# A change to a kernel

A Trainium2 kernel in raw Bass. Each change is traced through the code before it is run; then its result is given, and at the end why.

## The inputs

From the reference program:

~~~python
D_MODEL = 1024
BATCH = 1
SEQ = 512
DEPTH = 1
DEC_BATCH = 1
DEC_SEQ = 1024
PAST_LEN = 128
HEAD_DIM = 64
HQ_A = 8
HKV_A = 2
H_B = 8
D_MIX = (HQ_A + H_B) * HEAD_DIM
SPLITS = (HQ_A * HEAD_DIM,
          HQ_A * HEAD_DIM + HKV_A * HEAD_DIM,
          HQ_A * HEAD_DIM + 2 * HKV_A * HEAD_DIM,
          HQ_A * HEAD_DIM + 2 * HKV_A * HEAD_DIM + H_B * HEAD_DIM,
          HQ_A * HEAD_DIM + 2 * HKV_A * HEAD_DIM + 2 * H_B * HEAD_DIM)
D_IN = HQ_A * HEAD_DIM + 2 * HKV_A * HEAD_DIM + 3 * H_B * HEAD_DIM
WINDOW = 128
BLK = 128
ROPE_THETA = 500000.0
ROT_DIM = HEAD_DIM // 4
GRID_W = 64
NA_ROWS = 8
NA_COLS = 16
NA_QROWS = 2
N_COLBLK = GRID_W // NA_COLS
KEY_COLS = 2 * NA_COLS
N_EXPERTS = 16
CAP_FACTOR = 2
D_EXPERT = 2 * D_MODEL
RMS_EPS = 1e-6
NEG_INF = -1e30
kernel_name = "hymba_window_natten_ec_moe_encoder"
_drawn_inputs = setup_inputs
def setup_inputs(seed: int = 0) -> dict:
    key = jax.random.key(seed)
    ks = jax.random.split(key, 16)
    f32 = jnp.float32
    nrm = lambda k, shape, s: jax.random.normal(k, shape, f32) * s
    return {
        "x_prompt": nrm(ks[0], (BATCH, SEQ, D_MODEL), 1.0),
        "x_sample": nrm(ks[1], (DEC_BATCH, DEC_SEQ, D_MODEL), 1.0),
        "g_attn": 1.0 + nrm(ks[2], (DEPTH, D_MODEL), 0.01),
        "w_in": nrm(ks[3], (DEPTH, D_MODEL, D_IN), D_MODEL ** -0.5),
        "g_out_a": 1.0 + nrm(ks[4], (DEPTH, HQ_A * HEAD_DIM), 0.01),
        "g_out_b": 1.0 + nrm(ks[5], (DEPTH, H_B * HEAD_DIM), 0.01),
        "sink_a": nrm(ks[6], (DEPTH, HQ_A), 0.5),
        "rpb_b": nrm(ks[7], (DEPTH, H_B, 2 * NA_ROWS - 1, 2 * NA_COLS - 1), 0.1),
        "w_out": nrm(ks[8], (DEPTH, D_MIX, D_MODEL), D_MIX ** -0.5),
        "g_ffn": 1.0 + nrm(ks[9], (DEPTH, D_MODEL), 0.01),
        "w_router": nrm(ks[10], (DEPTH, D_MODEL, N_EXPERTS), D_MODEL ** -0.5),
        "w_gate": nrm(ks[11], (DEPTH, N_EXPERTS, D_MODEL, D_EXPERT), D_MODEL ** -0.5),
        "w_up": nrm(ks[12], (DEPTH, N_EXPERTS, D_MODEL, D_EXPERT), D_MODEL ** -0.5),
        "w_down": nrm(ks[13], (DEPTH, N_EXPERTS, D_EXPERT, D_MODEL), D_EXPERT ** -0.5),
        "g_final": 1.0 + nrm(ks[14], (D_MODEL,), 0.01),
    }
def setup_inputs(seed=0):
    import zlib
    import numpy as np
    out = dict(_drawn_inputs(seed))
    spreads = {}
    factors = {'g_attn': 3.62,
     'g_out_a': 7.271,
     'g_out_b': 17.638,
     'sink_a': 64.0,
     'g_ffn': 6.211,
     'g_final': 32.886}
    for name, (base, spread) in spreads.items():
        noise = np.random.default_rng([zlib.crc32(name.encode()), seed]).standard_normal(out[name].shape)
        drawn = base * np.exp(spread * noise) if base else spread * noise
        out[name] = __import__('jax').numpy.asarray(drawn.astype(out[name].dtype))
    for name, factor in factors.items():
        out[name] = (out[name] * factor).astype(out[name].dtype)
    return out
~~~

## The kernel

This version passes the check below. Parts that the changes do not touch are left out, as marked.

~~~python
import numpy as np
from contextlib import ExitStack
import concourse.bass as bass
from concourse import mybir
F32 = mybir.dt.float32
F32R = mybir.dt.float32r
BF16 = mybir.dt.bfloat16
U32 = mybir.dt.uint32
ACT = mybir.ActivationFunctionType
ALU = mybir.AluOpType
AX = mybir.AxisListType
P = 128
D = 1024
DT = D // P
S_TOK, P_TOK = 1024, 512
# ... lines 16 to 18 left out
GROUP = 512
G_TILES = GROUP // P
GROUPS = TOK // GROUP
HD = 64
ROT_HALF = 8
GRID_W = 64
KEY_ROWS = 8
QA, KA, VA, QB, KB = 4, 1, 1, 4, 4
ROTATED = QA + KA
FIRST_QB = ROTATED + VA
# ... lines 29 to 31 left out
CHUNKS = TURNED + VB
# ... lines 33 to 35 left out
SCALE = float(HD) ** -0.5
NEG = -1e30
EXPERTS = 16
DF = 2048
FT = DF // P
S_CAP, P_CAP = 2 * S_TOK // EXPERTS, 2 * P_TOK // EXPERTS
CAP = S_CAP + P_CAP
SEGMENTS = 4
SEG_AT = 32
SEG_ROWS = SEG_AT * (SEGMENTS - 1) + EXPERTS
PROMPT_AT = 2 * SEG_AT
S_SEG, P_SEG = S_TOK // 2, P_TOK // 2
# ... lines 48 to 50 left out
    def at(self, rows, chunk, first, n):
        if first < S_TOK:
            return self.sample[rows, chunk, first:first + n]
        return self.prompt[rows, chunk, first - S_TOK:first - S_TOK + n]
# ... lines 55 to 57 left out
    def tiles(self, first, n):
        if first < S_TILES:
            return self.sample[:, first:first + n, :]
        return self.prompt[:, first - S_TILES:first - S_TILES + n, :]
class Heads:
    def __init__(self, q, k, v, flipped, x1_hi, x1_lo, w_halves, near_stored):
        self.q, self.k, self.v, self.flipped = q, k, v, flipped
# ... lines 65 to 68 left out
        self.ident, self.eps, self.band, self.sink, self.gain_out = ident, eps, band, sink, gain_out
# ... lines 70 to 76 left out
        self.m_hi, self.m_lo = sb("ld_m_hi", [P, DT, P], F32R)[:], sb("ld_m_lo", [P, DT, P], F32R)[:]
# ... lines 78 to 83 left out
        rows = keep.q.prompt[:].rearrange("p (a b) c -> p a (b c)", b=2)
        self.x, self.h = [rows[:, i, :] for i in range(2)], [rows[:, 2 + i, :] for i in range(2)]
        sums = keep.k.prompt[:, 0:4, :].rearrange("p (a b) c -> p a (b c)", b=2)
# ... lines 87 to 90 left out
        self.normed, self.turned = sem("ld_normed"), sem("ld_turned")
        self.hi_m, self.lo_m, self.hi_w, self.lo_w = (sem(f"ld_{n}") for n in ("hi_m", "lo_m", "hi_w", "lo_w"))
        self.stored = [sem(f"ld_stored{i}") for i in range(O_SLOTS)]
    def store(self, sp, d, b, bi):
        slot = bi % O_SLOTS
# ... lines 96 to 101 left out
ROW_HALF = [slice(k * P // 2, (k + 1) * P // 2) for k in range(2)]
def by_block(turned):
    return turned[:].rearrange("p (j c) -> p j c", j=DT)
# ... lines 105 to 109 left out
    for last in both_halves:
# ... lines 111 to 113 left out
        self.rows, self.best, self.at, self.lists, self.gates, self.index = rows, best, at, lists, gates, index
        self.steps = steps
def buffers(nc, ctx):
    def sb(name, shape, dt=F32):
        return ctx.enter_context(nc.sbuf_tensor(name, shape, dt))
    def ps(name, shape, dt=F32):
        return ctx.enter_context(nc.psum_tensor(name, shape, dt))
    def sem(name):
        return ctx.enter_context(nc.semaphore(name))
# ... lines 123 to 148 left out
def project(nc, d, keep, shared):
    ctx = ExitStack()
    with ctx:
        sb, ps, sem = buffers(nc, ctx)
        W_SLOTS, AHEAD, OUTS, PAIR = 3, 2, 4, 2
# ... lines 154 to 157 left out
        ident, eps = shared.ident, shared.eps
# ... lines 159 to 171 left out
        raw = sb("pj_raw", [P, 2, GROUP])
        turned = sb("pj_turned", [P, GROUP])
        near = sb("pj_near", [P, G_TILES, NEAR_WIDTH])
        out_ps = [ps(f"pj_out{i}", [P, 512]) for i in range(OUTS)]
# ... lines 176 to 192 left out
        scaled = sem("pj_scaled")
# ... lines 194 to 199 left out
        N = GROUPS * CHUNKS
# ... lines 201 to 215 left out
        def rows(t):
# ... lines 217 to 277 left out
        def _(act):
            def split(i):
                act.wait_ge(w_in[i % W_SLOTS], 16 * (i // W_SLOTS + 1))
                if i >= W_SLOTS:
                    act.wait_ge(chunk_done, i - W_SLOTS + 1)
                act.activation(w_hi[:, i % W_SLOTS, :, :].rearrange("p j c -> p (j c)"),
                               w[:, i % W_SLOTS, :], ACT.Copy).then_inc(hi_w, 1)
# ... lines 285 to 291 left out
            def take_root(g):
                tiles = slice(g * G_TILES, (g + 1) * G_TILES)
                act.wait_ge(squared, root_with(g) - 1)
                act.activation(rt[:, tiles], ss[:, tiles], ACT.Sqrt, bias=eps[:, 0:1],
                               scale=1.0 / D).then_inc(squared, 1)
            def high(g, j):
# ... lines 298 to 300 left out
                act.activation(x_hi[g][:, j, :], xr[:, j, :], ACT.Copy,
                               scale=gain[:, j:j + 1]).then_inc(hi_x, 1)
# ... lines 303 to 317 left out
            for i in range(N + 1):
                if 0 < i:
                    g, q = divmod(i - 1, CHUNKS)
                    if q < RAWS:
# ... lines 322 to 324 left out
                        act.activation(raw[:, q % 2, :], out_of(g, q)[:], ACT.Copy,
                                       scale=SCALE if q < QA else 1.0).then_inc(taken, 1)
                    elif q == CHUNKS - 1:
# ... lines 328 to 330 left out
                        for k, t in enumerate(LAST_ORDER):
# ... lines 332 to 336 left out
                            act.activation(near[:, t, :], near_ps[t][:], ACT.Copy,
                                           scale=rs[:, tile:tile + 1]).then_inc(near_taken, 1)
# ... lines 339 to 349 left out
        def _(dve):
            def split(i):
                dve.wait_ge(hi_w, i + 1)
                dve.tensor_tensor(w_lo[:, i % W_SLOTS, :, :].rearrange("p j c -> p (j c)"),
                                  w[:, i % W_SLOTS, :],
                                  w_hi[:, i % W_SLOTS, :, :].rearrange("p j c -> p (j c)").bitcast(F32),
                                  ALU.subtract).then_inc(lo_w, 1)
            def invert(g):
                tiles = slice(g * G_TILES, (g + 1) * G_TILES)
                dve.wait_ge(squared, root_with(g))
                inverse_root(dve, refined, g * REFINE, ss[:, tiles], rt[:, tiles],
                             [tmp[:, i, :] for i in range(3)], rs[:, tiles], 1.0 / D)
                if g:
                    dve.wait_ge(turned_back, rs_turned_with(g - 1))
                dve.tensor_copy(rs_wide[:], rs[:, tiles].unsqueeze(2).broadcast_to([P, G_TILES, P])).then_inc(widened, 1)
            def spread(g):
# ... lines 366 to 369 left out
                dve.tensor_tensor(cos[:], cos[:], rs_row[:], ALU.mult).then_inc(spread_out, 1)
                dve.tensor_tensor(sin[:], sin[:], rs_row[:], ALU.mult).then_inc(spread_out, 1)
# ... lines 372 to 377 left out
            def rotate(g, q):
# ... lines 379 to 381 left out
                dve.stream_shuffle(turned[:], mine, TURN).then_inc(rotated, 1)
                dve.wait_ge(rotated, 3 * r + 1)
                dve.tensor_tensor(turned[:], turned[:], sin[:], ALU.mult).then_inc(rotated, 1)
                dve.tensor_tensor(mine, mine, cos[:], ALU.mult).then_inc(rotated, 1)
                dve.wait_ge(rotated, 3 * r + 3)
                dst = (keep.q.at(slice(0, P), q, g * GROUP, GROUP) if q < QA
                       else keep.k.at(slice(0, P), 0, g * GROUP, GROUP))
                dve.tensor_tensor(dst, mine, turned[:], ALU.add).then_inc(again_done, 1)
                dve.wait_ge(again_done, r + 1)
            def scale_out(g, q):
                t0, src = g * GROUP, out_of(g, q)[:]
                dve.wait_ge(chunk_done, g * CHUNKS + q + 1)
                if q < FIRST_KB:
                    dst = keep.q.at(slice(0, P), QA + q - FIRST_QB, t0, GROUP)
                    dve.tensor_tensor(dst.rearrange("p (s r c) -> p r s c", s=STRIPS, r=Q_ROWS),
                                      src.rearrange("p (r s c) -> p r s c", s=STRIPS, r=Q_ROWS),
                                      rs_row[:].rearrange("p (r s c) -> p r s c", s=STRIPS, r=Q_ROWS),
                                      ALU.mult).then_inc(scaled, 1)
                else:
                    dve.scalar_tensor_tensor(out=keep.k.at(slice(0, P), KA + q - FIRST_KB, t0, GROUP), in0=src,
                                             scalar=SCALE, in1=rs_row[:], op0=ALU.mult,
                                             op1=ALU.mult).then_inc(scaled, 1)
# ... lines 404 to 411 left out
            for i in range(N + 2):
# ... lines 413 to 425 left out
                if q == ROTATED and g < GROUPS:
                    tiles = slice(g * G_TILES, (g + 1) * G_TILES)
                    dve.wait_ge(turned_back, v_turned_with(g))
                    dve.tensor_tensor(keep.v.tiles(g * G_TILES, G_TILES), v_ps[:].rearrange("p (t c) -> p t c", t=G_TILES),
                                      rs[:, tiles].unsqueeze(2).broadcast_to([P, G_TILES, P]), ALU.mult).then_inc(v_copied, 1)
# ... lines 431 to 437 left out
        def _(pe):
# ... lines 439 to 456 left out
            for i in range(N + 1):
                g, n = divmod(i, CHUNKS)
                if i < N:
                    pe.wait_ge(lo_w, i + 1)
                    s = i % W_SLOTS
                    if n < TURNED:
                        before = g * TURNED + n - OUTS
                        if before >= 0:
# ... lines 465 to 467 left out
                            else:
                                pe.wait_ge(scaled, bg * SCALED + bn - RAWS + 1)
# ... lines 470 to 492 left out
                if q == ROTATED:
# ... lines 494 to 497 left out
                    for t in range(G_TILES):
                        c = slice(t * P, (t + 1) * P)
                        last = nc.tensor.transpose(v_ps[:, c], raw[:, ROTATED % 2, c], ident[:])
                    last.then_inc(turned_back, 1)
WINDOW_KEYS = 3 * P
FLIPS = 6
O_SLOTS = 4
PAIRS = 4
STRIPS, Q_ROWS, Q_COLS, K_COLS = 4, 8, 16, 32
KEY_COL = [0, 8, 24, 40]
STRIP_COLS = [24, K_COLS, K_COLS, 24]
BIAS_STRIPS = [0, 1, 3]
NEAR_KEYS = 12 * K_COLS
V_ROWS = P // K_COLS
NEAR_ROWS = [(0, 0, 12), (8, 4, 12), (0, 0, 8)]
GRID_H = [16, 16, 8]
V_TILES = [(0, V_ROWS * i) for i in range(4)] + [(S_TOK, V_ROWS * i) for i in range(2)]
class Window:
    def __init__(self, tile, first_key, keys, mask_at):
        self.window = True
        self.tile, self.first_key, self.keys, self.mask_at = tile, first_key, keys, mask_at
        self.tiles, self.tile_keys = keys // P, P
class Near:
    def __init__(self, number, kind, strip):
        self.window = False
        self.number, self.kind, self.strip = number, kind, strip
        self.group = 0 if kind < 2 else S_TOK
        self.q_row, self.k_row, self.rows = NEAR_ROWS[kind]
        self.cols = STRIP_COLS[strip]
        self.keys = self.rows * self.cols
        self.tiles, self.tile_keys = self.rows // V_ROWS, V_ROWS * self.cols
        self.v_tiles = [V_TILES.index((self.group, self.k_row + V_ROWS * i)) for i in range(self.tiles)]
def attention_blocks():
    window = []
    for first, tiles in ((0, S_TILES), (S_TILES, TILES - S_TILES)):
        for b in range(tiles):
            lo, hi = max(b - 1, 0), min(b + 1, tiles - 1)
            window.append(Window(first + b, first + lo, (hi - lo + 1) * P, (lo - b + 1) * P))
    near = [Near(3 * strip + kind, kind, strip) for strip in range(STRIPS) for kind in range(3)]
    lead = 2
    turns = [b for pair in zip(window[lead:], near) for b in pair]
    return window[:lead] + turns + near[len(window) - lead:]
def attend(nc, d, keep, shared, lead):
    ctx = ExitStack()
    with ctx:
        sb, ps, sem = buffers(nc, ctx)
        blocks = attention_blocks()
        units = [(b, pair, bi) for bi, b in enumerate(blocks) for pair in range(PAIRS)]
        N = len(units)
        sample = [bi for bi, b in enumerate(blocks) if (b.first_key < S_TILES if b.window else b.kind < 2)]
        SAMPLE_DONE = sample[-1]
# ... lines 549 to 555 stand in the diff
        raw = sb("at_raw", [P, 2 * PAIRS, NEAR_KEYS + 1])
        probs = sb("at_probs", [P, PROBS, NEAR_KEYS + 1])
        flipped = keep.flipped
        o, stored = lead.out, lead.stored
# ... lines 560 to 579 stand in the diff
        added = sem("at_added")
        exped = sem("at_exped")
        inverted = sem("at_inverted")
        flipped_ps = sem("at_flipped_ps")
        copied = [sem("at_copied_act"), sem("at_copied_dve")]
        v_in = [sem(f"at_v_in{i}") for i in range(2)]
        weighed = sem("at_weighed")
        o_copied = sem("at_o_copied")
        o_turned = sem("at_o_turned")
        scaled = sem("at_scaled")
        block = ctx.enter_context(nc.Block())
        @block.sync
        def _(sp):
            def load_bias(n):
                b = blocks[near_start[n] // PAIRS]
                slot, strip = n % BIASES, BIAS_STRIPS.index(1 if b.strip == 2 else b.strip)
                sp.dma_start(bias[:, slot, :, 0:b.keys],
                             d["near_bias"][b.kind, strip][:, :, 0:b.keys]).then_inc(bias_in[slot], 16)
            def load_values(n):
                strip, i = divmod(n, len(V_TILES))
                first = V_TILES[i][0] // GRID_W + V_TILES[i][1]
                cols = STRIP_COLS[strip]
                rows = d["v_grid"][first:first + V_ROWS, KEY_COL[strip]:KEY_COL[strip] + cols, :]
                sp.dma_start(v_near[0:V_ROWS * cols, n % V_SLOTS, :], rows).then_inc(v_in[strip % 2], 16)
            load_bias(0)
            sp.wait_ge(keep.near_stored, 16 * TILES)
            for n in range(len(V_TILES)):
                load_values(n)
            for n in range(1, BIASES):
                load_bias(n)
            values = len(V_TILES)
            for bi, b in enumerate(blocks):
                sp.wait_ge(scaled, PAIRS * (bi + 1))
                if bi + 1 < len(blocks):
                    lead.store(sp, d, b, bi)
                if not b.window:
                    if b.number + BIASES < len(near_start):
                        load_bias(b.number + BIASES)
                done = len(V_TILES) * sum(x.kind == 2 for x in blocks[:bi + 1] if not x.window)
                for n in range(values, min(values + 2, V_SLOTS + done, len(V_TILES) * STRIPS)):
                    load_values(n)
                    values = n + 1
                if bi == FIRST_TILES:
                    for i in range(O_SLOTS):
                        sp.wait_ge(stored[i], 16 * ((bi - i) // O_SLOTS + 1))
                    for t in range(2):
                        sp.dma_start(lead.o[t], d["o"][t]).then_inc(lead.o_in[t], 16)
                if bi in (WINDOWS_DONE, SAMPLE_DONE):
                    for j in range(QA) if bi == WINDOWS_DONE else range(QA, DT):
                        sp.dma_start(lead.w[:, j, :], d["w_out"][j]).then_inc(lead.w_in[j], 16)
        @block.scalar
        def _(act):
            def split(j):
# ... lines 633 to 664 stand in the diff
            dve.tensor_scalar(neg_sink[:], sink[:], -1.0, None, ALU.mult).then_inc(negated, 1)
# ... lines 666 to 720 stand in the diff
        @block.tensor
        def _(pe):
# ... lines 723 to 796 stand in the diff
LISTED = 8 * (EARLY + P_ROUNDS)
CLOSING = 2
SAMPLE_ROWS, ALL_ROWS, PROMPT_ROWS = (
    (slice(0, SEG_AT + EXPERTS), S_SEG), (slice(0, SEG_ROWS), S_SEG), (slice(PROMPT_AT, SEG_ROWS), P_SEG))
def take_best(dve, route, lists, r):
    found, placed, dropped = route.steps
    (part, width), c = lists, slice(8 * r, 8 * r + 8)
    rows, other = (route.rows[part, i, 0:width] for i in (r % 2, 1 - r % 2))
    if r:
        dve.wait_ge(dropped, r)
    dve.max(route.best[part, c], rows).then_inc(found, 1)
    dve.wait_ge(found, r + 1)
    dve.max_index(route.at[part, c], route.best[part, c], rows).then_inc(placed, 1)
    if r + 1 == EARLY + P_ROUNDS:
        return
    if r + 1 == S_ROUNDS:
        part, width = PROMPT_ROWS
        rows, other = (route.rows[part, i, 0:width] for i in (r % 2, 1 - r % 2))
    dve.match_replace(other, route.best[part, c], rows, -2.0).then_inc(dropped, 1)
ROUTER_COLS = 32
ROUTER_PARTS = P // ROUTER_COLS
LOGITS = slice(P, P + EXPERTS)
def mix(nc, d, route, shared, lead):
    ctx = ExitStack()
    with ctx:
        sb, ps, sem = buffers(nc, ctx)
        HALF, FIRST = D // 2, Lead.FIRST
        w, rest = lead.w, DT - Lead.EARLY_HI
        w_hi_rest = sb("mx_w_hi", [P, rest, D], F32R)
        w_hi, w_lo = lead.w_hi + [w_hi_rest[:, j, :] for j in range(rest)], lead.w_lo
        w_router = sb("mx_w_router", [P, DT, ROUTER_COLS])
        gather_parts = sb("mx_gather_parts", [P, EXPERTS])
        parts = sb("mx_parts", [P, P])
        gain_out, ident, eps = shared.gain_out, shared.ident, shared.eps
        gain_router = sb("mx_gain_router", [P, DT])
        gain_ffn = sb("mx_gain_ffn", [P, D])
        o, x, x2, h, merged = lead.o, lead.x, lead.x2, lead.h, lead.merged
        m_hi = [lead.m_hi, sb("mx_m_hi", [P, DT, P], F32R)]
        m_lo = [lead.m_lo, sb("mx_m_lo", [P, DT, P], F32R)]
        ht = sb("mx_ht", [P, DT, P])
        junk = sb("mx_junk", [P, D], BF16)
        lead_cols, later = slice(0, 2 * FIRST), slice(2 * FIRST, 2 * FIRST + 2)
        ss1, rt1, rs1 = (x[:, later] for x in (lead.ss, lead.rt, lead.rs))
        ss2, rt2, rs2 = (sb(f"mx_{n}2", [P, 1]) for n in ("ss", "rt", "rs"))
        tmp1, tmp2 = lead.tmp, sb("mx_tmp2", [P, 3, 1])
        neg_raw, neg_top, e_sum, e_inv, table = (
            sb(f"mx_{n}", [P, 1]) for n in ("neg_raw", "neg_top", "e_sum", "e_inv", "table"))
        e_aff, aff = sb("mx_e_aff", [P, EXPERTS]), sb("mx_aff", [P, 2, EXPERTS])
        bank = [ps(f"mx_ps{i}", [P, 512]) for i in range(8)]
# ... lines 846 to 852 left out
        turned1, turned2 = lead.turned, sem("mx_turned2")
        hi_m, lo_m = lead.hi_m, lead.lo_m
# ... lines 855 to 860 left out
        topped, exped, inverted, aff_made = (sem(f"mx_{n}") for n in ("topped", "exped", "inverted", "aff_made"))
# ... lines 862 to 870 left out
        def _(sp):
# ... lines 872 to 888 left out
            for i in range(O_SLOTS):
                sp.wait_ge(lead.stored[i], 16 * (2 * TILES // O_SLOTS))
# ... lines 891 to 901 left out
        def _(pool):
            pool.memset(route.rows[:], -2.0).then_inc(ready, 1)
# ... lines 904 to 912 left out
        def _(act):
            squares = 0
            def square(src, dst):
                nonlocal squares
                act.wait_ge(squared, squares)
                act.activation(junk[:, 0:src.shape[-1]], src, ACT.Square, accum_out=dst).then_inc(squared, 1)
                squares += 1
            def take_root2():
                act.wait_ge(squared, squares)
                act.activation(rt2[:], ss2[:], ACT.Sqrt, bias=eps[:], scale=1.0 / D).then_inc(root2, 1)
            def copy_ht(t):
                for k in range(2):
# ... lines 925 to 927 left out
                    act.activation(ht[:, :, ROW_HALF[k]], by_block(bank[6 + k]), ACT.Copy).then_inc(ht_copied, 1)
            def split(j):
                act.wait_ge(w_in[j], 16)
                act.activation(w_hi[j], w[:, j, :], ACT.Copy, scale=gain_out[:, j:j + 1]).then_inc(hi_w, 1)
# ... lines 932 to 935 left out
            def take_root1(cols):
                act.wait_ge(squared, squares)
                act.activation(lead.rt[:, cols], lead.ss[:, cols], ACT.Sqrt, bias=eps[:],
                               scale=1.0 / HALF).then_inc(root1, 1)
            def raise_m(n):
                for k in range(2):
# ... lines 942 to 944 left out
                    act.activation(m_hi[n % 2][:, :, ROW_HALF[k]], by_block(bank[k]), ACT.Copy).then_inc(hi_m, 1)
# ... lines 946 to 954 left out
            for s in range(1, TILES + 1):
# ... lines 956 to 963 left out
                if n < TILES:
                    act.wait_ge(refined, refined_with(n))
                    act.wait_ge(turned1, 2 * n)
                    for k in range(2):
                        c = slice(k * HALF, (k + 1) * HALF)
                        act.activation(merged[:, c], o[n % 2][:, c], ACT.Copy,
                                       scale=rs1[:, k:k + 1]).then_inc(normed1, 1)
# ... lines 971 to 973 left out
                if 0 <= t:
# ... lines 975 to 979 left out
                    act.activation(parts[:], bank[6][:, 0:P], ACT.Copy).then_inc(parts_copied, 1)
                    act.activation(table[:], eps[:], ACT.Exp)
                    act.wait_ge(topped, 2 * (t + 1))
                    act.activation(e_aff[:], bank[6][:, LOGITS], ACT.Exp, bias=neg_top[:], scale=rs2[:],
                                   accum_out=e_sum[:]).then_inc(exped, 1)
                if 0 <= t:
# ... lines 986 to 989 left out
                    act.activation(route.rows[row:row + EXPERTS, first, col:col + P], bank[7][0:EXPERTS, 0:P],
                                   ACT.Copy).then_inc(rowed, 1)
        @block.vector
        def _(dve):
# ... lines 994 to 1002 left out
            def split(j):
                dve.wait_ge(hi_w, j + 1)
                dve.scalar_tensor_tensor(out=w_lo[j], in0=w[:, j, :], scalar=gain_out[:, j:j + 1],
                                         in1=w_hi[j].bitcast(F32), op0=ALU.mult,
                                         op1=ALU.subtract).then_inc(lo_w, 1)
            def lower(n):
                for k in range(2):
                    dve.wait_ge(hi_m, 2 * n + k + 1)
                    dve.tensor_tensor(m_lo[n % 2][:, :, ROW_HALF[k]], by_block(bank[k]),
                                      m_hi[n % 2][:, :, ROW_HALF[k]].bitcast(F32), ALU.subtract).then_inc(lo_m, 1)
# ... lines 1013 to 1097 left out
        def _(pe):
# ... lines 1099 to 1121 left out
            def both(s, tiles):
# ... lines 1123 to 1137 left out
            for s in range(TILES + 1):
# ... lines 1139 to 1157 left out
                if 0 <= t:
# ... lines 1159 to 1161 left out
                    for j in range(DT):
                        g = j % ROUTER_PARTS * ROUTER_COLS
                        last = nc.tensor.matmul(bank[6][g:g + ROUTER_COLS, 0:P], w_router[:, j, :], ht[:, j, :],
                                                start=j < ROUTER_PARTS, stop=j >= DT - ROUTER_PARTS,
                                                tile_position=(0, g))
# ... lines 1167 to 1186 left out
        self.listed, self.turned, self.taken = sem("ch_listed"), sem("ch_turned"), sem("ch_taken")
        self.compared, self.moved, self.done = sem("ch_compared"), sem("ch_moved"), sem("ch_done")
        self.prepared = sem("ch_prepared")
        self.second, self.mine, self.span, self.bank = second, mine, span, bank
# ... lines 1191 to 1198 left out
def list_sample(act, route, ch):
    act.wait_ge(route.steps[1], S_ROUNDS)
    for h in range(2):
        best, at, lists, base = best_of(route, False, h)
# ... lines 1203 to 1206 left out
        best, at, lists, base = best_of(route, True, h)
# ... lines 1208 to 1219 left out
    turned = ch.bank[:, 0:2 * SEG_ROWS].rearrange("p (l s e) -> p l s e", l=2, e=EXPERTS)
# ... lines 1221 to 1238 left out
        last = nc.tensor.transpose(ch.bank[:, i * SEG_ROWS:(i + 1) * SEG_ROWS], route.lists[:, i, :],
                                   ident[0:SEG_ROWS, 0:SEG_ROWS])
# ... lines 1241 to 1256 left out
def experts(nc, d, route, shared):
    ctx = ExitStack()
    with ctx:
        sb, ps, sem = buffers(nc, ctx)
        SLOTS, AHEAD = 4, 3
# ... lines 1262 to 1264 left out
        ident, eps = shared.ident, shared.eps
# ... lines 1266 to 1447 left out
        P_LOW, S_LOW = CAP, CAP + P_CAP
# ... lines 1449 to 1452 left out
        X_ROWS = [slice(i * P_CAP, (i + 1) * P_CAP) for i in range(FILLS)]
# ... lines 1454 to 1465 left out
            def split(n0, c):
                act.wait_ge(w_in[c % SLOTS], n0 * (16 // SLOTS) + 16 * (c // SLOTS + 1))
                act.activation(w_hi[:, c % SLOTS, :], w[:, c % SLOTS, :], ACT.Copy).then_inc(hi_w, 1)
# ... lines 1469 to 1558 left out
            def split(n0, c):
                dve.wait_ge(hi_w, n0 + c + 1)
                dve.tensor_tensor(w_lo[:, c % SLOTS, :], w[:, c % SLOTS, :], w_hi[:, c % SLOTS, :].bitcast(F32),
                                  ALU.subtract).then_inc(lo_w, 1)
# ... lines 1563 to 1688 left out
            def fill(n):
                both = ident[:].bitcast(BF16)
                for _ in range(n):
                    nc.tensor.matmul(up_ps[:, 0, 0:2 * P], both[:, 0:P], both, start=True, stop=True)
# ... lines 1693 to 1780 left out
            rows=sb("rows", [P, 2, S_SEG]),
# ... lines 1782 to 1788 left out
        ident, eps = sb("ident", [P, P]), sb("eps", [P, 1])
# ... lines 1790 to 1792 left out
                ident, eps, sb("band", [P, WINDOW_KEYS]), sb("sink", [P, 2 * PAIRS]), sb("gain_out", [P, DT]),
# ... lines 1794 to 1817 left out
    span = lambda a, n=P: list(range(a, a + n))
# ... lines 1819 to 1823 left out
    q0, k0, _ = NEAR_ROWS[kind]
    q, k = np.arange(P)[:, None], np.arange(NEAR_KEYS)[None, :]
    cols = STRIP_COLS[strip]
# ... lines 1827 to 1852 left out
    turned, near = columns()
# ... lines 1854 to 1856 left out
    bias = []
    for kind in range(len(NEAR_ROWS)):
        for strip in BIAS_STRIPS:
# ... lines 1860 to 1898 left out
~~~

## The check

Each version is built for the chip and then run in the instruction-level simulator with its race detector on. The run must end, and the outputs must be finite and agree with the reference within bounds. A version can fail by a data race, a semaphore race, a deadlock, NaN or inf, wrong values, a read of memory that it has not written, or a refusal by the build. The simulator fills memory that was never written with NaN and refuses most reads of bytes that still belong to an earlier tile.

## Change 1, to the kernel above

~~~diff
--- before.py
+++ after.py
@@ -549,7 +549,7 @@
         WINDOWS_DONE = [bi for bi in sample if blocks[bi].window][-1]
         FIRST_TILES = [bi for bi, b in enumerate(blocks) if not b.window and b.kind == 0][-1]
         near_start = {b.number: PAIRS * bi for bi, b in enumerate(blocks) if not b.window}
-        PROBS, STATS, BIASES, V_SLOTS, SCORES = 4, 8, 3, 2 * len(V_TILES), 3
+        PROBS, STATS, BIASES, V_SLOTS, SCORES = 6, 8, 3, 2 * len(V_TILES) - 1, 4
         bias = sb("at_bias", [P, BIASES, 2 * PAIRS, NEAR_KEYS])
         ident, band, sink = shared.ident, shared.band, shared.sink
         neg_sink = sb("at_neg_sink", [P, 2 * PAIRS])
@@ -560,20 +560,21 @@
         o_turn = sb("at_o_turn", [P, 2, P])
         neg_top, sums, rden = (sb(f"at_{n}", [P, STATS, 2]) for n in ("neg_top", "sums", "rden"))
         v_near = sb("at_v_near", [P, V_SLOTS, PAIRS * P])
-        score = [ps(f"at_score{i}", [P, 512]) for i in range(SCORES)]
-        flip_ps = [ps(f"at_flip{i}", [P, 512]) for i in range(2)]
-        mixed_ps = ps("at_mixed", [P, 512])
-        out_ps = ps("at_out", [P, 2, 512])
-        lead_ps = score[0:2]
+        score_ps = ps("at_score", [P, SCORES, 512])
+        score = [score_ps[:, i, :] for i in range(SCORES)]
+        flip_ps = ps("at_flip", [P, 2, 512])
+        mixed_ps = [ps(f"at_mixed{i}", [P, 512]) for i in range(2)]
+        out_ps = [score_ps[:, 2 * i:2 * i + 2, WINDOW_KEYS:WINDOW_KEYS + HD] for i in range(2)]
+        lead_ps = [flip_ps[:, i, :] for i in range(2)]
+        LAG = 6
         ROWS = [slice(i * HD, (i + 1) * HD) for i in range(2)]
-        FLIP, WEIGH, OUT, STEPS = 2, 4, 4, N + 4
         def flip_to(v, i):
             tiles = units[v][0].tiles
             both = flipped[0:units[v][0].tile_keys, 2 * v % FLIPS:2 * v % FLIPS + 2, 0:tiles * P]
             return both.rearrange("p h (c q) -> p h c q", q=P)[:, :, :, i * HD:(i + 1) * HD]
         def flip_from(v, i):
             tiles = units[v][0].tiles
-            return flip_ps[i][0:units[v][0].tile_keys, 0:2 * tiles * HD].rearrange("p (h c q) -> p h c q", h=2, q=HD)
+            return flip_ps[0:units[v][0].tile_keys, i, 0:2 * tiles * HD].rearrange("p (h c q) -> p h c q", h=2, q=HD)
         bias_in = [sem(f"at_bias_in{i}") for i in range(BIASES)]
         negated = sem("at_negated")
         scored = sem("at_scored")
@@ -633,32 +634,48 @@
                 act.wait_ge(lead.w_in[j], 16)
                 act.activation(lead.w_hi[j], lead.w[:, j, :], ACT.Copy,
                                scale=shared.gain_out[:, j:j + 1]).then_inc(lead.hi_w, 1)
-            for u in range(STEPS):
-                if 0 <= u - FLIP < N:
-                    v = u - FLIP
-                    act.wait_ge(flipped_ps, 2 * v + 1)
-                    if 2 * v >= FLIPS:
-                        act.wait_ge(weighed, v - FLIPS // 2 + 1)
-                    act.activation(flip_to(v, 0), flip_from(v, 0), ACT.Copy).then_inc(copied[0], 1)
-                if u < N:
-                    b, r = units[u][0], u % STATS
-                    if u >= PROBS // 2:
-                        act.wait_ge(flipped_ps, 2 * (u - PROBS // 2) + 2)
-                    pair, n = units[u][1], b.keys + b.window
-                    for h in range(2):
-                        act.wait_ge(added, 2 * u + h + 1)
-                        act.activation(probs[:, (2 * u + h) % PROBS, 0:n],
-                                       raw[:, 2 * pair + h, NEAR_KEYS - b.keys:NEAR_KEYS - b.keys + n],
-                                       ACT.Exp, bias=neg_top[:, r, h:h + 1], scale=-1.0,
-                                       accum_out=sums[:, r, h:h + 1]).then_inc(exped, 1)
-                if u == N - 1:
+            def copy_flips(v):
+                act.wait_ge(flipped_ps, 2 * v + 1)
+                if 2 * v >= FLIPS:
+                    act.wait_ge(weighed, v - FLIPS // 2 + 1)
+                act.activation(flip_to(v, 0), flip_from(v, 0), ACT.Copy).then_inc(copied[0], 1)
+            def copy_mixed(v):
+                act.wait_ge(weighed, v + 1)
+                if v >= 2:
+                    act.wait_ge(o_turned, v - 1)
+                act.activation(o_turn[:, v % 2, :], mixed_ps[v % 2][:, 0:P], ACT.Copy).then_inc(o_copied, 1)
+            def exponential(u, h):
+                b, r = units[u][0], u % STATS
+                if u >= PROBS // 2:
+                    act.wait_ge(flipped_ps, 2 * (u - PROBS // 2) + 2)
+                pair, n = units[u][1], b.keys + b.window
+                act.wait_ge(added, 2 * u + h + 1)
+                act.activation(probs[:, (2 * u + h) % PROBS, 0:n],
+                               raw[:, 2 * pair + h, NEAR_KEYS - b.keys:NEAR_KEYS - b.keys + n],
+                               ACT.Exp, bias=neg_top[:, r, h:h + 1], scale=-1.0,
+                               accum_out=sums[:, r, h:h + 1]).then_inc(exped, 1)
+            for a in range(0, N + 6, 2):
+                if 0 <= a - 3 < N:
+                    copy_flips(a - 3)
+                if 0 <= a - 1 < N:
+                    exponential(a - 1, 0)
+                if 0 <= a - 5 < N:
+                    copy_mixed(a - 5)
+                if 0 <= a - 1 < N:
+                    exponential(a - 1, 1)
+                if 0 <= a - 4 < N:
+                    copy_mixed(a - 4)
+                if 0 <= a - 2 < N:
+                    copy_flips(a - 2)
+                if a < N:
+                    exponential(a, 0)
+                    exponential(a, 1)
+                if a == N:
                     split(0)
-                if u == N + 1:
-                    for k in range(2):
-                        act.wait_ge(lead.turned, k + 1)
-                        act.activation(lead.m_hi[:, :, ROW_HALF[k]], by_block(lead_ps[k]), ACT.Copy).then_inc(lead.hi_m, 1)
-                if u == N + 2:
-                    split(1)
+            for k in range(2):
+                act.wait_ge(lead.turned, k + 1)
+                act.activation(lead.m_hi[:, :, ROW_HALF[k]], by_block(lead_ps[k]), ACT.Copy).then_inc(lead.hi_m, 1)
+            split(1)
         @block.vector
         def _(dve):
             dve.wait_ge(shared.later_in, 48)
@@ -666,55 +683,67 @@
             dve.wait_ge(negated, 1)
             dve.tensor_copy(raw[:, :, NEAR_KEYS:], neg_sink[:].unsqueeze(2)).then_inc(negated, 1)
             dve.wait_ge(negated, 2)
-            for u in range(STEPS):
-                v = u - WEIGH + 1
-                if 0 <= v < N:
-                    dve.wait_ge(weighed, v + 1)
-                    if v >= 2:
-                        dve.wait_ge(o_turned, v - 1)
-                    dve.tensor_copy(o_turn[:, v % 2, :], mixed_ps[:, 0:P]).then_inc(o_copied, 1)
-                if u < N:
-                    b, pair, bi = units[u]
-                    r = u % STATS
-                    if not b.window and pair == 0:
-                        dve.wait_ge(bias_in[b.number % BIASES], 16 * (b.number // BIASES + 1))
-                    for h in range(2):
-                        dve.wait_ge(scored, 2 * u + h + 1)
-                        if b.window:
-                            add = band[:, b.mask_at:b.mask_at + b.keys]
-                            above = neg_sink[:, 2 * pair + h:2 * pair + h + 1]
-                        else:
-                            add = bias[:, b.number % BIASES, 2 * pair + h, 0:b.keys]
-                            above = 3.0e38
-                        dve.tensor_tensor_reduce(out=raw[:, 2 * pair + h, NEAR_KEYS - b.keys:NEAR_KEYS],
-                                                 in0=score[(2 * u + h) % SCORES][:, 0:b.keys], in1=add, scale=-1.0, scalar=above,
-                                                 op0=ALU.add, op1=ALU.min,
-                                                 accum_out=neg_top[:, r, h:h + 1]).then_inc(added, 1)
-                if 0 <= u - FLIP < N:
-                    v, r = u - FLIP, (u - FLIP) % STATS
-                    dve.wait_ge(exped, 2 * v + 2)
-                    dve.reciprocal(rden[:, r, :], sums[:, r, :]).then_inc(inverted, 1)
-                    dve.wait_ge(flipped_ps, 2 * v + 2)
-                    if 2 * v >= FLIPS:
-                        dve.wait_ge(weighed, v - FLIPS // 2 + 1)
-                    dve.tensor_copy(flip_to(v, 1), flip_from(v, 1)).then_inc(copied[1], 1)
-                if u >= OUT:
-                    v, r = u - OUT, (u - OUT) % STATS
-                    b, pair, bi = units[v]
-                    dve.wait_ge(o_turned, v + 1)
-                    dve.wait_ge(inverted, v + 1)
-                    if pair == 0 and bi >= O_SLOTS:
-                        dve.wait_ge(stored[bi % O_SLOTS], 16 * (bi // O_SLOTS))
-                    if b.window:
-                        dst = o[:, bi % O_SLOTS, :].rearrange("p (h c e) -> p h c e", h=2, c=PAIRS)[:, :, pair, :]
-                    else:
-                        dst = o[:, bi % O_SLOTS, pair * P:(pair + 1) * P].rearrange("p (h e) -> p h e", h=2)
-                    own = out_ps[:, :, 0:HD]
-                    dve.tensor_tensor(dst, own,
-                                      rden[:, r, :].unsqueeze(2).broadcast_to([P, 2, HD]),
-                                      ALU.mult).then_inc(scaled, 1)
-                if u >= N + 2:
-                    k = u - (N + 2)
+            def bound(u, h):
+                b, pair, bi = units[u]
+                r = u % STATS
+                if not b.window and pair == 0 and h == 0:
+                    dve.wait_ge(bias_in[b.number % BIASES], 16 * (b.number // BIASES + 1))
+                dve.wait_ge(scored, 2 * u + h + 1)
+                if u >= LAG:
+                    dve.wait_ge(o_turned, u - LAG + 1)
+                if b.window:
+                    add = band[:, b.mask_at:b.mask_at + b.keys]
+                    above = neg_sink[:, 2 * pair + h:2 * pair + h + 1]
+                else:
+                    add = bias[:, b.number % BIASES, 2 * pair + h, 0:b.keys]
+                    above = 3.0e38
+                dve.tensor_tensor_reduce(out=raw[:, 2 * pair + h, NEAR_KEYS - b.keys:NEAR_KEYS],
+                                         in0=score[(2 * u + h) % SCORES][:, 0:b.keys], in1=add, scale=-1.0, scalar=above,
+                                         op0=ALU.add, op1=ALU.min,
+                                         accum_out=neg_top[:, r, h:h + 1]).then_inc(added, 1)
+            def invert(v):
+                r = v % STATS
+                dve.wait_ge(exped, 2 * v + 2)
+                dve.reciprocal(rden[:, r, :], sums[:, r, :]).then_inc(inverted, 1)
+            def copy_flips(v):
+                dve.wait_ge(flipped_ps, 2 * v + 2)
+                if 2 * v >= FLIPS:
+                    dve.wait_ge(weighed, v - FLIPS // 2 + 1)
+                dve.tensor_copy(flip_to(v, 1), flip_from(v, 1)).then_inc(copied[1], 1)
+            def share(v):
+                r = v % STATS
+                b, pair, bi = units[v]
+                dve.wait_ge(o_turned, v + 1)
+                dve.wait_ge(inverted, v + 1)
+                if pair == 0 and bi >= O_SLOTS:
+                    dve.wait_ge(stored[bi % O_SLOTS], 16 * (bi // O_SLOTS))
+                if b.window:
+                    dst = o[:, bi % O_SLOTS, :].rearrange("p (h c e) -> p h c e", h=2, c=PAIRS)[:, :, pair, :]
+                else:
+                    dst = o[:, bi % O_SLOTS, pair * P:(pair + 1) * P].rearrange("p (h e) -> p h e", h=2)
+                dve.tensor_tensor(dst, out_ps[v % 2], rden[:, r, :].unsqueeze(2).broadcast_to([P, 2, HD]),
+                                  ALU.mult).then_inc(scaled, 1)
+            for a in range(0, N + 8, 2):
+                if 0 <= a - 3 < N:
+                    copy_flips(a - 3)
+                if 0 <= a - 4 < N:
+                    invert(a - 4)
+                if a < N:
+                    bound(a, 0)
+                    bound(a, 1)
+                if 0 <= a - 6 < N:
+                    share(a - 6)
+                if 0 <= a - 2 < N:
+                    copy_flips(a - 2)
+                if 0 <= a - 3 < N:
+                    invert(a - 3)
+                if a + 1 < N:
+                    bound(a + 1, 0)
+                    bound(a + 1, 1)
+                if 0 <= a - 5 < N:
+                    share(a - 5)
+                if a >= N + 4:
+                    k = (a - N - 4) // 2
                     dve.wait_ge(lead.hi_m, k + 1)
                     dve.tensor_tensor(lead.m_lo[:, :, ROW_HALF[k]], by_block(lead_ps[k]),
                                       lead.m_hi[:, :, ROW_HALF[k]].bitcast(F32), ALU.subtract).then_inc(lead.lo_m, 1)
@@ -723,74 +752,83 @@
             def fill(n):
                 both = ident[:].bitcast(BF16)
                 for _ in range(n):
-                    nc.tensor.matmul(score[2][:, 0:2 * P], both[:, 0:P], both, start=True, stop=True)
-            for u in range(STEPS):
-                if u < N:
-                    b, pair, bi = units[u]
+                    nc.tensor.matmul(mixed_ps[0][:, 0:2 * P], both[:, 0:P], both, start=True, stop=True)
+            def scores(u):
+                b, pair, bi = units[u]
+                for h in range(2):
+                    if 2 * u + h >= SCORES:
+                        pe.wait_ge(added, 2 * u + h - SCORES + 1)
+                    if u >= LAG + 2:
+                        pe.wait_ge(scaled, u - LAG - 1)
+                    rows = slice(h * HD, (h + 1) * HD)
+                    if b.window:
+                        q = keep.q.at(rows, pair, b.tile * P, P)
+                        k = keep.k.at(rows, 0, b.first_key * P, b.keys)
+                    else:
+                        q0 = b.kind * GROUP + b.strip * P
+                        q = keep.q.at(rows, QA + pair, q0, P)
+                        k_rows = keep.k.at(rows, KA + pair, b.group + b.k_row * GRID_W, b.rows * GRID_W)
+                        k = k_rows.rearrange("p (r c) -> p r c", c=GRID_W)[:, :, KEY_COL[b.strip]:KEY_COL[b.strip] + b.cols]
+                    nc.tensor.matmul(score[(2 * u + h) % SCORES][:, 0:b.keys], q, k, start=True, stop=True).then_inc(scored, 1)
+            def flips(v):
+                tiles, span = units[v][0].tiles, units[v][0].tile_keys
+                for i in range(2):
+                    if v >= 1:
+                        pe.wait_ge(copied[i], v)
+                for h in range(2):
+                    pe.wait_ge(exped, 2 * v + h + 1)
+                    for c in range(tiles):
+                        turned = [nc.tensor.transpose(
+                            flip_ps[0:span, i, (h * tiles + c) * HD:(h * tiles + c + 1) * HD],
+                            probs[ROWS[i], (2 * v + h) % PROBS, c * span:(c + 1) * span], ident[ROWS[i], ROWS[i]])
+                            for i in range(2)]
+                for last in turned:
+                    last.then_inc(flipped_ps, 1)
+            def turn_mixed(v):
+                pe.wait_ge(o_copied, v + 1)
+                if v + LAG >= N:
+                    pe.wait_ge(added, min(2 * (v + LAG - 1), 2 * N))
+                    pe.wait_ge(scaled, v - 1)
+                turned = [nc.tensor.transpose(out_ps[v % 2][:, h, :], o_turn[ROWS[h], v % 2, :],
+                                              ident[ROWS[h], ROWS[h]]) for h in range(2)]
+                turned[1].then_inc(o_turned, 1)
+            def weigh(v):
+                b, pair, bi = units[v]
+                if not b.window and pair == 0:
+                    pe.wait_ge(v_in[b.strip % 2], 16 * len(V_TILES) * (b.strip // 2 + 1))
+                if v >= 2:
+                    pe.wait_ge(o_copied, v - 1)
+                for h in range(2):
+                    pe.wait_ge(copied[h], v + 1)
+                tiles, span = b.tiles, b.tile_keys
+                for i in range(tiles):
                     for h in range(2):
-                        if 2 * u + h >= SCORES:
-                            pe.wait_ge(added, 2 * u + h - SCORES + 1)
-                        rows = slice(h * HD, (h + 1) * HD)
                         if b.window:
-                            q = keep.q.at(rows, pair, b.tile * P, P)
-                            k = keep.k.at(rows, 0, b.first_key * P, b.keys)
+                            values = keep.v.tiles(b.first_key + i, 1)[:, 0, h * HD:(h + 1) * HD]
                         else:
-                            q0 = b.kind * GROUP + b.strip * P
-                            q = keep.q.at(rows, QA + pair, q0, P)
-                            k_rows = keep.k.at(rows, KA + pair, b.group + b.k_row * GRID_W, b.rows * GRID_W)
-                            k = k_rows.rearrange("p (r c) -> p r c", c=GRID_W)[:, :, KEY_COL[b.strip]:KEY_COL[b.strip] + b.cols]
-                        nc.tensor.matmul(score[(2 * u + h) % SCORES][:, 0:b.keys], q, k, start=True, stop=True).then_inc(scored, 1)
-                if 0 <= u - FLIP < N:
-                    v = u - FLIP
-                    tiles, span = units[v][0].tiles, units[v][0].tile_keys
-                    for i in range(2):
-                        if v >= 1:
-                            pe.wait_ge(copied[i], v)
-                    for h in range(2):
-                        pe.wait_ge(exped, 2 * v + h + 1)
-                        for c in range(tiles):
-                            turned = [nc.tensor.transpose(
-                                flip_ps[i][0:span, (h * tiles + c) * HD:(h * tiles + c + 1) * HD],
-                                probs[ROWS[i], (2 * v + h) % PROBS, c * span:(c + 1) * span], ident[ROWS[i], ROWS[i]])
-                                for i in range(2)]
-                    for last in turned:
-                        last.then_inc(flipped_ps, 1)
-                if u >= OUT:
-                    v = u - OUT
-                    pe.wait_ge(o_copied, v + 1)
-                    if v >= 1:
-                        pe.wait_ge(scaled, v)
-                    turned = [nc.tensor.transpose(out_ps[:, h, 0:HD], o_turn[ROWS[h], v % 2, :],
-                                                  ident[ROWS[h], ROWS[h]]) for h in range(2)]
-                    turned[1].then_inc(o_turned, 1)
-                for v in (u - WEIGH + 1,):
+                            slot = (len(V_TILES) * b.strip + b.v_tiles[i]) % V_SLOTS
+                            values = v_near[0:span, slot, pair * P + h * HD:pair * P + (h + 1) * HD]
+                        last = nc.tensor.matmul(mixed_ps[v % 2][h * HD:(h + 1) * HD, 0:P], values,
+                                                flipped[0:span, (2 * v + h) % FLIPS, i * P:(i + 1) * P],
+                                                start=i == 0, stop=i == tiles - 1, tile_position=(0, h * HD))
+                last.then_inc(weighed, 1)
+            for a in range(0, N + 8, 2):
+                for u in (a - 1, a):
+                    if 0 <= u < N:
+                        scores(u)
+                    if 0 <= u - LAG < N:
+                        turn_mixed(u - LAG)
+                if 0 <= a - 3 < N:
+                    flips(a - 3)
+                for v in (a - 5, a - 4):
                     if 0 <= v < N:
-                        b, pair, bi = units[v]
-                        if not b.window and pair == 0:
-                            pe.wait_ge(v_in[b.strip % 2], 16 * len(V_TILES) * (b.strip // 2 + 1))
-                        if v >= 1:
-                            pe.wait_ge(o_copied, v)
-                        for h in range(2):
-                            pe.wait_ge(copied[h], v + 1)
-                        tiles, span = b.tiles, b.tile_keys
-                        for i in range(tiles):
-                            for h in range(2):
-                                if b.window:
-                                    values = keep.v.tiles(b.first_key + i, 1)[:, 0, h * HD:(h + 1) * HD]
-                                else:
-                                    slot = (len(V_TILES) * b.strip + b.v_tiles[i]) % V_SLOTS
-                                    values = v_near[0:span, slot, pair * P + h * HD:pair * P + (h + 1) * HD]
-                                last = nc.tensor.matmul(mixed_ps[h * HD:(h + 1) * HD, 0:P], values,
-                                                        flipped[0:span, (2 * v + h) % FLIPS, i * P:(i + 1) * P],
-                                                        start=i == 0, stop=i == tiles - 1, tile_position=(0, h * HD))
-                        last.then_inc(weighed, 1)
-                if u == N:
-                    pe.wait_ge(added, 2 * N)
-                if u >= N:
-                    fill(3 if u < STEPS - 1 else 8)
-                if u == N:
+                        weigh(v)
+                if 0 <= a - 2 < N:
+                    flips(a - 2)
+                if a == N + 4:
                     pe.wait_ge(lead.o_in[0], 16)
                     turn_rows(nc, lead_ps, lead.o[0], ident, lead.turned)
+            fill(8)
 S_ROUNDS, P_ROUNDS = S_CAP // 8, P_CAP // 8
 EARLY_ROUNDS = {S_TILES + 1: (1, 1, 1), S_TILES + 2: (1, 1, 1), S_TILES + 3: (1, 1, 1), S_TILES + 4: (1, 1, 0)}
 EARLY = sum(sum(n) for n in EARLY_ROUNDS.values())
~~~

### Trace

1. The hunks, in order.
   - Constants: PROBS 4→6, V_SLOTS 12→11, SCORES 3→4.
   - PSUM: one `score_ps` of four banks; `flip_ps` as one two-bank tensor; `mixed_ps` two banks; `out_ps[i]` becomes columns 384:448 of score banks 2i, 2i+1; `lead_ps` becomes the flip banks; LAG=6.
   - ACT: loop over pairs of units; it takes over the mixed copy.
   - DVE: loop over pairs; `bound` waits on `o_turned`.
   - PE: loop over pairs; `scores` waits on `scaled`, `turn_mixed` lags six units, `fill` writes `mixed_ps[0]`.

2. Sizes. There are 12 window and 12 near blocks of four pairs, so N=96, which is even. PSUM: 4+2+2=8 banks, where the old form had 3+2+1+2=8. Scores take at most 3·128=384 or 12·32=384 columns, so 384:448 never overlaps them, and each matmul stays inside one 2 KiB bank. SBUF: probs grows by 2·385·4=3080 B and v_near shrinks by 512·4=2048 B, a net +1032 B per partition. The other buffers are left out, so no total can be formed.

3. Can PE and DVE meet in a score bank? The Trainium skill's PSUM page says two engines in one bank and quadrant collide even on disjoint columns, so bytes are not enough. Unit u uses banks 2(u%2)+h, and `turn_mixed(u-6)` uses the same pair.
   - `scores(u)` waits `added` for bound(u-2,h) and, from u=8, `scaled >= u-7`, which is share(u-8). Both earlier readers of the pair are finished.
   - `turn_mixed(u-6)` follows on PE. The next reader is bound(u), held by `dve.wait_ge(o_turned, u - LAG + 1)`, that is u-5, so it starts after that transpose.
   - share(u-6) waits the same `o_turned`; the next PE write to the pair is `scores(u+2)`, which waits `scaled >= u-5`.
   - u=6: scores(6) waits added 10, so bound(4) is finished, and no share has happened yet. u=8: scaled 1.
   
   The line on `o_turned` in `bound` closes the middle of the run.

4. The tail has no scores to carry the waits. `turn_mixed(90)`: added ≥ min(190,192)=190, so bound(94) is over; scaled ≥ 89, so share(88) is over. `turn_mixed(91)`: added ≥ 192, scaled ≥ 90. `turn_mixed(95)`: scaled ≥ 94, so share(93) is over. Parities match each time; no overlap.

5. Row tiles. Scores from rows h go to a bank of parity h; the mixed transposes from ROWS[h] go to bank 2i+h; flips from ROWS[i] go to flip bank i. Two row tiles do not share a bank in these. `weigh` gives its two heads different column tiles, in disjoint quadrants.

6. Is `raw` overwritten before exp reads it? bound(u+4) reuses the row of bound(u). On DVE, bound(a) follows `invert(a - 4)`, which waits `exped >= 2(a-4)+2`; bound(a+1) follows `invert(a - 3)`. So the old exponent has been taken in both cases. The same waits cover `neg_top` at distance eight. `sums` of u-8 is read by an invert before bound(u), whose `added` the exponent needs; `rden[v%8]` was used by share(v-8), before bound(v) on DVE, whose `added` exponential(v) needs, and invert(v) waits `exped >= 2v+2`.

7. `probs`, six slots: exponential(u) waits `flipped_ps >= 2(u-3)+2`, and slot 2u+h was last 2(u-3)+h. `flipped`: both copies wait weighed ≥ v-2, which is weigh(v-3). `mixed_ps`: weigh(v) waits o_copied ≥ v-1, so copy_mixed(v-2) is over. `o_turn`: copy_mixed(v) waits o_turned ≥ v-1, so turn_mixed(v-2) has read it. `flip_ps`: flips(v) waits both `copied` ≥ v. Each reuse distance equals its slot count.

8. Do the loops visit every unit once and in order? DVE shares: a=6 gives 0,1; a=100 gives 94,95. Inverts: a=4 gives 0,1; a=98 gives 95. Flip copies: a=2 gives 0, a=4 gives 1,2, a=98 gives 95. ACT mixed copies: a=4 gives 0, a=6 gives 1,2, a=100 gives 95. PE weighs: a=4 gives 0, a=100 gives 95; turn_mixed(95) at u=101 in a=102. All counts reach their thresholds.

9. Deadlock, start. PE a=0 runs scores(0); a=2 runs scores(1), scores(2) (added ≥ 1, 2), flips(0). ACT a=2 does exp(1), then copy_flips(0), exp(2). DVE a=2 does bound(2), copy_flips(0), then bound(3), which needs scores(3) from PE a=4, after flips(0). No cycle.

10. Deadlock, middle, a=40. scores(39) needs bound(37), share(31); DVE a=36 does both, needing scores(37) and turn_mixed(31), PE a=38. scores(40) needs bound(38) and share(32), DVE a=38, which follow copy_flips(35), whose flips(35) are in PE a=38 and need exp(35) from ACT a=36. flips(37) needs exp(37), ACT a=38. weigh(36) needs copy_flips(36), DVE and ACT a=38. flips(38) needs copy_flips(37), the first item of a=40 on both engines. turn_mixed(34) needs copy_mixed(34), ACT a=38. Every dependence points backwards.

11. Eleven value slots: could strip 1 starve? Loads stop at n=10 until a kind-2 block is finished. Number 2 is at bi=7, so n=11 (strip 1's sixth tile) is issued after scaled 32. Strip 1 begins at bi=9, unit 36; weigh(36) runs in PE a=40, and turn_mixed(31), which share(31) needs, runs in a=38. It does not starve. Later: n=17 at bi=13 against strip 2 at bi=15, n=23 at bi=19 against strip 3 at bi=21, the same distance.
   Overwriting: n < 11+done makes n-11 belong to a finished strip. Shared `v_in`: n=12 needs done ≥ 6 and n=18 needs done ≥ 12, so strips 2 and 3 add only after the earlier wait on that semaphore has been met.

12. The lead. `turn_rows` at a=100 follows weigh(95), which waited copied[0] and copied[1] ≥ 96, so both flip banks are free. Its `o_in[0]` comes from bi=21 after scaled 88, long satisfied. ACT reads after `lead.turned`, DVE after `hi_m`; k=0,1 occur at DVE a=100,102. DVE's share(95) waits for turn_mixed(95) at PE a=102, which does not wait on DVE's lead work. `fill(8)` writes `mixed_ps[0]` after turn_mixed(95) saw o_copied ≥ 96, so copy_mixed(94) has read it. `split(0)` comes after exp(95), no earlier than before. `lead_ps` items are now access patterns; `by_block` applies `[:]` to them, which is legal. The body of `turn_rows` is left out.

13. Operands. `share` has one PSUM input, [P,2,64] over two banks; `copy_mixed` reads PSUM into SBUF on ACT; the transposes are [64,128] to [128,64] fp32 with a matching identity block. All are legal.

14. Weighing. No fault was met. The riskiest access is the output transpose inside live score banks, closed by `bound`'s wait on `o_turned` together with `scores`' wait on `scaled`. What remains open is the unformed SBUF total, up 1032 B, and the unprinted `turn_rows`. The forecast is that the version should pass.

Verdict before the run: it passes the check (chance of passing: 90 in 100).

### Result

The version passed the check. It also gave the right result on a Trainium2 chip.

## Why change 1 passed

A near version failed with a data race:

~~~text
PsumBankConflict: PSUM bank conflict (core 0): Activation READ(at_flip) and the earlier PE WRITE(at_flip) both use PSUM bank 4, partitions 0-31, and nothing orders them: the earlier instruction is PE instruction #1451 and engine Activation is only synchronized with PE instructions through #1449.
Prior Instruction I-4975 :  PE Matmult wait:S[at_o_copied]>=1 out=[dt.float32@at_flip_set+384:[[1024, 128], [1, 64]]] in=[dt.float32@ident_set:[[128, 64], [1, 64]], dt.float32@at_o_turn_set:[[256, 64], [1, 128]]] start_tensor_calc=True stop_tensor_calc=True is_transpose=True tile_size=(64, 128) tile_position=(0, 0) 
[cut]
~~~

From that version to this one (the hunks that bear on the fault; 5 others are left out):

~~~diff
--- before.py
+++ after.py
@@ -561,10 +561,11 @@
         neg_top, sums, rden = (sb(f"at_{n}", [P, STATS, 2]) for n in ("neg_top", "sums", "rden"))
         v_near = sb("at_v_near", [P, V_SLOTS, PAIRS * P])
-        score = [ps(f"at_score{i}", [P, 512]) for i in range(SCORES)]
+        score_ps = ps("at_score", [P, SCORES, 512])
+        score = [score_ps[:, i, :] for i in range(SCORES)]
         flip_ps = ps("at_flip", [P, 2, 512])
         mixed_ps = [ps(f"at_mixed{i}", [P, 512]) for i in range(2)]
-        FREE = 2 * WINDOW_KEYS // P * HD
-        out_ps = [flip_ps[:, :, FREE + i * HD:FREE + (i + 1) * HD] for i in range(2)]
-        lead_ps = score[0:2]
+        out_ps = [score_ps[:, 2 * i:2 * i + 2, WINDOW_KEYS:WINDOW_KEYS + HD] for i in range(2)]
+        lead_ps = [flip_ps[:, i, :] for i in range(2)]
+        LAG = 6
         ROWS = [slice(i * HD, (i + 1) * HD) for i in range(2)]
         def flip_to(v, i):
@@ -686,4 +690,6 @@
                     dve.wait_ge(bias_in[b.number % BIASES], 16 * (b.number // BIASES + 1))
                 dve.wait_ge(scored, 2 * u + h + 1)
+                if u >= LAG:
+                    dve.wait_ge(o_turned, u - LAG + 1)
                 if b.window:
                     add = band[:, b.mask_at:b.mask_at + b.keys]
@@ -753,4 +759,6 @@
                     if 2 * u + h >= SCORES:
                         pe.wait_ge(added, 2 * u + h - SCORES + 1)
+                    if u >= LAG + 2:
+                        pe.wait_ge(scaled, u - LAG - 1)
                     rows = slice(h * HD, (h + 1) * HD)
                     if b.window:
@@ -779,5 +787,6 @@
             def turn_mixed(v):
                 pe.wait_ge(o_copied, v + 1)
-                if v >= 2:
+                if v + LAG >= N:
+                    pe.wait_ge(added, min(2 * (v + LAG - 1), 2 * N))
                     pe.wait_ge(scaled, v - 1)
                 turned = [nc.tensor.transpose(out_ps[v % 2][:, h, :], o_turn[ROWS[h], v % 2, :],
@@ -808,8 +817,8 @@
                     if 0 <= u < N:
                         scores(u)
+                    if 0 <= u - LAG < N:
+                        turn_mixed(u - LAG)
                 if 0 <= a - 3 < N:
                     flips(a - 3)
-                if 0 <= a - 7 < N:
-                    turn_mixed(a - 7)
                 for v in (a - 5, a - 4):
                     if 0 <= v < N:
@@ -817,12 +826,8 @@
                 if 0 <= a - 2 < N:
                     flips(a - 2)
-                if 0 <= a - 6 < N:
-                    turn_mixed(a - 6)
-                if a == N + 2:
-                    pe.wait_ge(added, 2 * N)
+                if a == N + 4:
                     pe.wait_ge(lead.o_in[0], 16)
                     turn_rows(nc, lead_ps, lead.o[0], ident, lead.turned)
-                if a > N:
-                    fill(3 if a < N + 6 else 8)
+            fill(8)
 S_ROUNDS, P_ROUNDS = S_CAP // 8, P_CAP // 8
 EARLY_ROUNDS = {S_TILES + 1: (1, 1, 1), S_TILES + 2: (1, 1, 1), S_TILES + 3: (1, 1, 1), S_TILES + 4: (1, 1, 0)}
~~~

The change could most easily have broken where it writes the turned output into banks that another engine reads for other data. A PSUM page of the Trainium skill states the rule: two engines that access one bank and quadrant at the same time collide, disjoint columns included.

The near version put `out_ps` in `flip_ps` from column `FREE`, which is 384. The message names `at_flip_set+384` and a wait on `at_o_copied>=1`, so the PE write is the h=0 transpose of `turn_mixed(0)`, issued there after `flips(4)`. The Activation read is likely `copy_flips(4)`; the part of the message shown does not print it. Its `act.wait_ge(flipped_ps, 2 * v + 1)` covers the flips (likely #1449), not #1451.

This version puts `out_ps` in the score banks, which only the vector engine reads. Unit u and `turn_mixed(u - 6)` share a bank pair. `dve.wait_ge(o_turned, u - LAG + 1)` holds `bound(u)` behind that transpose. `pe.wait_ge(scaled, u - LAG - 1)` in `scores` holds the next PE writes behind `share(u - 8)`. The `added` and `scaled` waits in `turn_mixed` do the same for v from 90 to 95. `share` itself waits `o_turned`.

The trace in hindsight. The forecast was right. Step 3 decided it, with step 4 for the tail: they took the bank, not the bytes, as the unit and paired each PE write with its reader. Recounted: scores(8) waits scaled 1; turn_mixed(90) waits added 190 and scaled 89; turn_mixed(95) waits scaled 94; n=11 is loaded after scaled 32.

Two doubts rested on left-out lines: the SBUF total in step 2 (a net +1032 B, which is right) and the body of `turn_rows` in step 12. The pass settles that it fits and that the lead's use of the flip banks raised no error in the check. The chip's right result is a separate observation.

To carry over. When a matmul or transpose output moves into spare columns of a PSUM bank that holds other data, check each other engine's read of that bank, in both directions, for a wait that covers the new write and not only the write of the data it reads.
